# A change to a kernel

A Trainium2 kernel in raw Bass. Each change is traced through the code before it is run; then its result is given, and at the end why.

## The inputs

From the reference program:

~~~python
D_MODEL = 1024
BATCH = 1
SEQ = 512
DEPTH = 1
MEM_LEN = 256
CONV_W = 512
CONV_WIDTH = 3
ATT_HEADS = 8
ATT_DH = 64
ATT_W = ATT_HEADS * ATT_DH
MOBA_BLOCK = 256
MOBA_TOPK = 3
Q_CHUNK = 16
MEM_HEADS = 4
MEM_DH = 128
MEM_W = MEM_HEADS * MEM_DH
NUM_BUCKETS = 32
MAX_EXACT = NUM_BUCKETS // 2
MAX_DISTANCE = 1024
D_FF = 2816
FFN_CONV_WIDTH = 3
N_BRANCHES = 3
RMS_EPS = 1e-6
NEG = -1e30
IN_SPLITS = [CONV_W, CONV_W, CONV_W, ATT_W, ATT_W, ATT_W, MEM_W, D_MODEL, D_MODEL, D_MODEL]
IN_COLS = sum(IN_SPLITS)
IN_OFFSETS = list(np.cumsum(IN_SPLITS)[:-1])
SSD_EXPAND = 2
SSD_D_INNER = SSD_EXPAND * D_MODEL
SSD_HEAD_DIM = 64
SSD_N_HEADS = SSD_D_INNER // SSD_HEAD_DIM
SSD_N_GROUPS = 4
SSD_D_STATE = 128
SSD_CONV = 4
SSD_CHUNK = 128
SSD_CONV_DIM = SSD_D_INNER + 2 * SSD_N_GROUPS * SSD_D_STATE
ATT_HEAD_DIM = 64
ATT_N_HEADS = D_MODEL // ATT_HEAD_DIM
ATT_N_KV = 4
ATT_WINDOW = 128
ATT_BLOCK = 128
ATT_SCALE = ATT_HEAD_DIM ** -0.5
ROPE_THETA = 500000.0
MOE_TOP_K = 2
def setup_inputs(seed=0):
    out = dict(first_inputs(seed))
    for name, value in second_inputs(seed + 1).items():
        if name != "x":
            out[name + "_2"] = value
    return out
def setup_inputs(seed=0):
    import zlib
    import numpy as np
    out = dict(_drawn_inputs(seed))
    spreads = {}
    factors = {'g_mem': 5.799,
     'b_gate': 8.0,
     'ffn_conv_b': 5.062,
     'norm1_g_2': 5.168,
     'conv_b_2': 4.745,
     'ssd_norm_g_2': 6.269,
     'q_norm_g_2': 8.0,
     'k_norm_g_2': 8.0,
     'sinks_2': 64.0,
     'norm2_g_2': 4.455,
     'b_router_group_2': 8.0,
     'b_router_expert_2': 8.0,
     'd_skip_2': 32.673}
    for name, (base, spread) in spreads.items():
        noise = np.random.default_rng([zlib.crc32(name.encode()), seed]).standard_normal(out[name].shape)
        drawn = base * np.exp(spread * noise) if base else spread * noise
        out[name] = __import__('jax').numpy.asarray(drawn.astype(out[name].dtype))
    for name, factor in factors.items():
        out[name] = (out[name] * factor).astype(out[name].dtype)
    return out
~~~

## The kernel

This version passes the check below. Parts that the changes do not touch are left out, as marked.

~~~python
import math
from contextlib import ExitStack
import numpy as np
import concourse.bass as bass
from concourse import mybir
F32 = mybir.dt.float32
I32 = mybir.dt.int32
ACT = mybir.ActivationFunctionType
ALU = mybir.AluOpType
AX = mybir.AxisListType.X
NEG = -1e30
EPS = 1e-6
CAP = 32
# ... lines 14 to 36 left out
ROW, NROW = offsets(ROWS)
CS, NCS = offsets(CST)
class Lane:
# ... lines 40 to 42 left out
    def wait(self, *toks):
        for t in toks:
# ... lines 45 to 49 left out
            sem, value = t
            if self.seen.get(id(sem), 0) < value:
                self.seen[id(sem)] = value
                self.ops.append(lambda e, s=sem, v=value: e.wait_ge(s, v))
    def do(self, fn, *toks, inc=True):
        self.wait(*toks)
        if not inc:
            self.ops.append(fn)
            return None
        self.n += 1
        self.ops.append(lambda e: fn(e).then_inc(self.sem, 1))
        return (self.sem, self.n)
    def dma(self, out, in_, *toks, how=None):
        k, m = self.dma_n % len(self.dma_sems), self.dma_n // len(self.dma_sems)
        self.dma_n += 1
        sem = self.dma_sems[k]
        if m:
            self.wait((sem, 16 * m))
        self.wait(*toks)
        fn = how or (lambda e: e.dma_start(out, in_))
        self.ops.append(lambda e: fn(e).then_inc(sem, 16))
        return (sem, 16 * (m + 1))
    def pending(self):
        out = [(self.sem, self.n)] if self.n else []
        for k, s in enumerate(self.dma_sems):
# ... lines 75 to 81 left out
class Body(Lane):
    def wait(self, *toks):
        for t in toks:
# ... lines 85 to 89 left out
            sem, value = t
            if self.seen.get(id(sem), 0) < value:
                self.seen[id(sem)] = value
                self.ops.append(lambda e, i, s=sem, v=value: self.until(e, s, i * self.gain[id(s)] + v))
    def until(self, e, sem, value):
        e.wait_ge(sem, value)
        if self.rest:
            e.sem_inc(self.rest, 1)
    def do(self, fn, *toks, inc=True):
        self.wait(*toks)
        if not inc:
            self.ops.append(lambda e, i: fn(e))
            return None
        self.n += 1
        self.ops.append(lambda e, i: fn(e).then_inc(self.sem, 1))
        return (self.sem, self.n)
    def dma(self, out, in_, *toks, how=None):
        sem = self.dma_sems[self.dma_n]
        self.dma_n += 1
        self.wait(*toks)
        fn = how or (lambda e, i: e.dma_start(out, in_))
        self.ops.append(lambda e, i: fn(e, i).then_inc(sem, 16))
        return (sem, 16)
class Ring:
    def __init__(self, n):
        self.free, self.i = [[] for _ in range(n)], 0
    def take(self):
        k = self.i % len(self.free)
        self.i += 1
        toks = self.free[k]
        assert toks is not None, "a place is taken before it was given back"
        self.free[k] = None
        return k, toks
    def give(self, k, *toks):
        self.free[k] = list(toks)
def zipped(a, b, na=1, nb=1):
    live = [(a, na), (b, nb)]
    while live:
        for g in list(live):
            for _ in range(g[1]):
                if next(g[0], StopIteration) is StopIteration:
                    live.remove(g)
                    break
def two_layers(nc, dram, out):
    ctx = ExitStack()
    with ctx:
        def sem(name):
# ... lines 137 to 143 stand in the diff
        def snap():
            return PE.pending() + DV.pending() + AC.pending() + PO.pending()
        def area(off, n):
            return AR[:, off:off + n]
        def cut(ap, a):
            return ap.rearrange("p (a b) -> p a b", a=a)
        top = [0]
        def alloc(n):
            top[0] += n
# ... lines 153 to 159 stand in the diff
        XN = cut(area(MGo, 4096), 4)
        stat_at = [0]
        def col(n):
            stat_at[0] += n
            assert stat_at[0] <= 560
            return AR[:, STo + stat_at[0] - n:STo + stat_at[0]]
        def cp(name, j=0, n=1):
            o = COL[name][0] + j
            return CP[:, o:o + n]
        def cc(name):
            return CC[:, CS[name][0]:CS[name][0] + CS[name][1]]
        def rr(name):
            return RR[:, ROW[name][0]:ROW[name][0] + ROW[name][1]]
        ident = cc("ident")
        def bank():
            k, toks = banks.take()
            return PS[:, k, :], toks, k
        def mm(o, l, r, start, stop, *toks, inc=False):
            return PE.do(lambda e: e.matmul(o, l, r, start=start, stop=stop), *toks, inc=inc)
        def tr(o, i, *toks, inc=False):
            return PE.do(lambda e: e.transpose(o, i, ident), *toks, inc=inc)
        def act(o, i, f, *toks, **kw):
            return AC.do(lambda e: e.activation(o, i, f, **kw), *toks)
        def ts(o, i, s1, s2, op0, op1, *toks, lane=None):
            return (lane or DV).do(lambda e: e.tensor_scalar(o, i, s1, s2, op0, op1), *toks)
        def ts1(o, i, s1, op0, *toks, lane=None):
            return (lane or DV).do(lambda e: e.tensor_scalar(o, i, s1, None, op0), *toks)
        def tt(o, a, b, op, *toks, lane=None):
            return (lane or DV).do(lambda e: e.tensor_tensor(o, a, b, op), *toks)
        def stt(o, a, s, b, op0, op1, *toks):
            return DV.do(lambda e: e.scalar_tensor_tensor(out=o, in0=a, scalar=s, in1=b, op0=op0, op1=op1), *toks)
        def cpy(o, i, *toks, lane=None):
# ... lines 192 to 198 stand in the diff
            return w, SP.dma(w, dram["wpack"][SLOT[name]], *toks), k
        t_x = [SP.dma(X[:, i, :], dram["x"][128 * i:128 * i + 128, :]) for i in range(4)]
        t_cp = AC.dma(CP, dram["cols"])
        t_cc = AC.dma(CC, dram["consts"])
        t_rr = AC.dma(RR, dram["rows"].to_broadcast([128, NROW]))
        t_ws = AC.dma(WS, dram["wsmall"])
        half = cc("half")
        def rstd(ss, n, width, *toks):
            a = ts(ss, ss, 1.0 / width, EPS, ALU.mult, ALU.add, *toks, lane=PO)
            return tt(ss, ss, half[:, 0:n], ALU.pow, a, t_cc, lane=PO)
        def norm_t(src, n, g, dst, xn, toks):
            ss = col(n)
# ... lines 211 to 227 left out
        def tile_t(w, wt, kt, c, rhs, n, toks):
            b, bt, bk = bank()
            for k in range(kt):
                p = mm(b[:, 0:n], w[:, k, c:c + 128], rhs[:, k, 0:n], k == 0, k == kt - 1, bt, wt, toks,
                       inc=(k == kt - 1))
            return b, p, bk
# ... lines 234 to 259 left out
        AT, QT, KT, QM = (cut(area(f + 2048 * i, 2048), 4) for i in range(4))
        VV = cut(area(f + 8192, 2048), 4)
# ... lines 262 to 266 left out
        GT = cut(area(f + 17920, 1024), 2)
# ... lines 268 to 276 left out
        b, bt, bk = bank()
# ... lines 278 to 285 left out
        def proj_t(name, dst, rhs, n, toks, lanes=(AC, DV)):
# ... lines 287 to 301 left out
        w, wt, wk = wload("v")
        t_v = []
# ... lines 304 to 311 left out
        w, wt, wk = wload("mv")
# ... lines 313 to 324 left out
        def attention_1():
# ... lines 326 to 375 left out
            for h in range(4):
# ... lines 377 to 406 left out
                for k in range(2):
                    p = mm(b, MV[:, k, 128 * h:128 * h + 128], PT[:, k, :], k == 0, k == 1, bt, ev, t_mv,
                           inc=(k == 1))
# ... lines 410 to 414 left out
        mg_done = [[] for _ in range(8)]
        gt_free = [[t_bv], [t_bv]]
        gt_i = [0]
        def gated(k, bias, w, wt, c, y, first):
            b, p, bk = tile_t(w, wt, 8, c, HT, 512, t_ht_now)
            g = gt_i[0] % 2
            gt_i[0] += 1
# ... lines 422 to 427 stand in the diff
                banks.give(yk, m)
                gt_free[g] = [m]
            else:
                m = tt(GT[:, g, :], GT[:, g, :], yb, ALU.mult, a, yp)
                banks.give(yk, m)
                m = tt(MG[:, k, :], MG[:, k, :], GT[:, g, :], ALU.add, m, mg_done[k])
                gt_free[g] = [m]
            mg_done[k] = [m]
            return p, yp
        def branch_1(yname, gname, bi, src, toks, first):
            wy, wyt, wyk = wload(yname)
            wy = cut(wy, 4)
            for s in range(2):
                w, wt, wk = wload(f"{gname}{s}")
# ... lines 442 to 449 stand in the diff
        t_ht_now = t_ht
        u_done = [None] * 4
        a_done = [None] * 4
        def dense_1():
            tc = proj_t("cc", CCB, HT, 512, t_ht + [mem_read])
            yield
            w, wt, wk = wload("cv")
# ... lines 457 to 468 left out
            w, wt, wk = wload("cb")
            for j in range(4):
                b, p, bk = tile_t(cut(w, 8), wt, 8, 128 * j, HT, 512, t_ht)
                m = tt(AT[:, j, :], AT[:, j, :], b, ALU.mult, p, a_done[j])
                banks.give(bk, m)
                a_done[j] = m
                yield
            wring.give(wk, p)
# ... lines 477 to 483 stand in the diff
            pass
        def out_rows(names, toks):
            ws = [wload(n) for n in names]
            parts = []
# ... lines 488 to 497 left out
        free = snap()
# ... lines 499 to 547 left out
        DT, DA, ACU, EXA, DTE, CDE = (area(f + 128 * i, 128) for i in range(6))
        f += 768
        CB = area(f, 512)
        PV = area(f + 512, 512)
        BR = cut(area(f + 1024, 512), 4)
        XS = cut(area(f + 1536, 2048), 4)
# ... lines 554 to 563 stand in the diff
        h32 = lambda name: rr(name).unsqueeze(1).to_broadcast([128, 4, 32])
        wdt = cut(WS[:, 0:256], 8)
        b, bt, bk = bank()
        for i in range(4):
            for k in range(8):
                p = mm(b[:, 32 * i:32 * i + 32], HT[:, k, 128 * i:128 * i + 128], wdt[:, k, :], k == 0, k == 7,
                       bt, t_ws, t_ht, inc=(i == 3 and k == 7))
# ... lines 571 to 577 left out
        t_dt = m
# ... lines 579 to 583 left out
        b, bt, bk = bank()
# ... lines 585 to 592 left out
        t_acu, t_dec = c1, [c3, c4, c5]
# ... lines 594 to 601 left out
        for name, dst, base, out_ in (("bm", BT, 16, t_bt), ("cm", CT, 20, t_ct)):
            w, wt, wk = wload(name)
            for j in range(4):
                b, p, bk = tile_t(cut(w, 8), wt, 8, 128 * j, HT, 512, t_ht)
                m, s = conv_silu(b, p, base + j, dst[:, j, :], start)
                banks.give(bk, m)
                out_.append(s)
            wring.give(wk, p)
        b4 = lambda ap, c, g: ap[:, 32 * c + 8 * g:32 * c + 8 * g + 8].unsqueeze(2).to_broadcast([128, 8, 64])
# ... lines 611 to 634 stand in the diff
                q = tr(b[:, 128 * c:128 * c + 128], BT[:, g, 128 * c:128 * c + 128], bt, t_bt, inc=(c == 3))
            t_br = act(BR, cut(b, 4), ACT.Copy, q, grp_free)
            banks.give(bk, t_br)
            b, bt, bk = bank()
            for c in range(4):
                q = mm(b[:, 128 * c:128 * c + 128], BT[:, g, 128 * c:128 * c + 128],
# ... lines 641 to 659 stand in the diff
                               ACU[:, o:o + 1], 0.0, ALU.subtract, ALU.min, q, t_acu, eb_free[c % 2])
# ... lines 661 to 673 stand in the diff
                    q = mm(b, CT[:, g, 128 * c:128 * c + 128], PV, True, True, bt, t_pv, t_ct, inc=True)
# ... lines 675 to 750 stand in the diff
        m = cpy(pf, IA[:, 0:4], t_ps)
        v48 = lambda ap: ap.rearrange("p (i d) -> p i d", i=4)
        m = tt(v48(R1), pf.unsqueeze(2).to_broadcast([128, 4, 8]), cc("invf").unsqueeze(1).to_broadcast([128, 4, 8]),
# ... lines 754 to 765 left out
        t_cs = ts(COS, COS, -2.0, 1.0, ALU.mult, ALU.add, m)
        t_qk = []
        t_v = []
        for s, name in enumerate(("q0", "q1", "kv")):
            w, wt, wk = wload(name)
            for i in range(4):
# ... lines 772 to 774 left out
                else:
                    e = cpy(QKf[:, i, 1024:1280], b[:, 0:256], p, start)
                    t_v.append(cpy(VV[:, i, :], b[:, 256:512], p, start))
                    e = t_v[-1]
# ... lines 779 to 887 stand in the diff
        parts = out_rows(["oo0", "oo1"], mg_done)
        t_x3 = []
        for i, halves in enumerate(parts):
            for h, (b, p, bk) in enumerate(halves):
                m = tt(X[:, i, 512 * h:512 * h + 512], X[:, i, 512 * h:512 * h + 512], b, ALU.add, p)
# ... lines 893 to 903 stand in the diff
        dnr.free = [[start] for _ in range(6)]
        wexp = dram["wexp"]
        def eload(ring, places, width, lo, n):
# ... lines 907 to 912 left out
        ss = col(4)
# ... lines 914 to 929 left out
        b, bt, bk = bank()
# ... lines 931 to 937 left out
        GL = RL[:, :, 0:8]
        OG, VG = (area(f + 32 * i, 32).rearrange("p (i g) -> p i g", i=4) for i in range(2))
# ... lines 940 to 944 left out
        gm, gs, v1, v2, ix = col(4), col(4), col(4), col(4), col(4)
        m = red(gm, GL, ALU.max, m)
        m2 = tt(VG, GL, bc(gm, 8), ALU.subtract, m, start)
        a = act(VG, VG, ACT.Exp, m2)
        m2 = red(gs, VG, ALU.add, a)
        m2 = DV.do(lambda e: e.reciprocal(gs, gs), m2)
# ... lines 951 to 975 left out
        b, bt, bk = bank()
# ... lines 977 to 982 left out
        PO_ = EL
# ... lines 984 to 1000 left out
        BEF = area(HTo, 31 * 64).rearrange("p (b e) -> p b e", b=31)
        bef = col(31)
        q1 = DV.do(lambda e: e.tensor_tensor(BEF, incl.unsqueeze(1).to_broadcast([128, 31, 64]),
                                             cc("iob").unsqueeze(2).to_broadcast([128, 31, 64]), ALU.is_le), m, start)
        q1 = red(bef, BEF, ALU.add, q1)
        q1 = ts1(bef, bef, 63.0, ALU.min, q1)
# ... lines 1007 to 1012 left out
        m1 = tt(S1, PO_, row(cc("e32"), 64), ALU.add, c1, start)
        m2 = tt(S2, PO_, row(NB, 64), ALU.add, m, c1, start)
        m1 = tt(S1, S1, S2, ALU.subtract, m1, m2)
        m2 = ts1(PO_, PO_, CAP - 0.5, ALU.is_lt, m1)
        m1 = tt(S1, S1, PO_, ALU.mult, m2)
        m1 = tt(S1, S1, S2, ALU.add, m1)
# ... lines 1019 to 1024 left out
        t_z = PO.dma(dram["tab"].rearrange("(p c) o -> p (c o)", p=128), IA[:, 16:63], z)
# ... lines 1026 to 1036 left out
        after = snap()
        gur.free[5] = [after]
        def expert(wid, gus, dns, xb, t_xb, fr, xt, hs, hd, ye):
            ne = len(gus)
            ev = []
            for hf in range(2):
                b, bt, bk = bank()
                for k in range(4):
                    p = tr(b[:, 128 * k:128 * k + 128], xb[:, 512 * hf + 128 * k:512 * hf + 128 * k + 128], bt, t_xb,
                           inc=(k == 3))
                o = xt[:, 4 * hf:4 * hf + 4, :]
                e = act(o, cut(b, 4), ACT.Copy, p, fr["xt"]) if hf else cpy(o, cut(b, 4), p, fr["xt"])
                banks.give(bk, e)
# ... lines 1050 to 1061 stand in the diff
            banks.give(bk, m)
            b, bt, bk = bank()
            for q in range(2):
                p = tr(b[:, 128 * q:128 * q + 128], hs[:, 128 * q:128 * q + 128], bt, m, inc=(q == 1))
            fr["hs"] = [p]
            e = cpy(hd, cut(b[:, 0:256], 2), p, fr["hd"])
# ... lines 1068 to 1087 stand in the diff
            s = blk % 2
            fr = frs[s]
            gu, dn = [], []
            for j in range(4):
# ... lines 1092 to 1099 left out
            tok, asg = IA[:, 128 + blk:129 + blk], IA[:, 16 + blk:17 + blk]
            t_g = PO.dma(None, None, t_h2d, t_tok, fr["xb"], how=lambda e, xb=xb, tok=tok: e.indirect_dma_start(
                xb, None, dram["h2d"], bass.IndirectOffsetOnAxis(ap=tok, axis=0), bounds_check=511,
                oob_is_err=False))
# ... lines 1104 to 1111 stand in the diff
            fr["ye"] = [t_y]
            t_ya.append(t_y)
        outer = (PE, DV, AC, PO, SP)
        oend = [snap()]
# ... lines 1116 to 1118 left out
        for lane in inner:
            lane.gain, lane.rest = gain, None
        inner[3].rest, inner[4].rest = sem("rest_pool"), sem("rest_sp")
        PE, DV, AC, PO, SP = inner
        banks_outer, banks = banks, Ring(8)
# ... lines 1124 to 1131 left out
        DV.ops.append(lambda e, i: dyn_idx(e, i).then_inc(DVi.sem, 1))
        DV.ops.append(lambda e, i: dyn_tok(e, i).then_inc(DVi.sem, 1))
        DVi = DV
        t_ix = (DV.sem, 2)
# ... lines 1136 to 1142 left out
        t_gu, t_dn, ys = expert(128, [(gw, t_w1, 0)], [(dw, t_w2, 0)], XB[:, 0, :], t_g, fr,
                                cut(XT[:, 0, :], 8), HS[:, 0, :], cut(HD[:, 0, :], 2), YE[:, 0, :])
# ... lines 1145 to 1147 left out
        for lane in inner:
            if lane.n:
                gain[id(lane.sem)] = lane.n
            for q in lane.dma_sems:
                gain[id(q)] = 16
        ends = [(lane.sem, lane.n) for lane in inner if lane.n] + [(q, 16) for lane in inner for q in lane.dma_sems]
        PE, DV, AC, PO, SP = outer
        banks = banks_outer
# ... lines 1156 to 1167 left out
        for lane, body in zip(outer, inner):
            lane.wait(t_be, t_tok)
# ... lines 1170 to 1177 left out
        for lane in (SP, AC, PO):
            SP.wait(lane.pending())
# ... lines 1180 to 1268 left out
    put("kv", tiles(w2, qo + 1024, qo + 1536))
# ... lines 1270 to 1282 left out
    rows = _np.zeros((1, NROW), _np.float32)
# ... lines 1284 to 1297 left out
    ins, dram = {}, {}
# ... lines 1299 to 1301 left out
        dram[name] = nc.dram_tensor(f"in_{name}", a.shape, _mybir.dt.from_np(a.dtype), kind="ExternalInput").ap()
    for name, shape, dt in (("bvec", [8, 128, 640], F32), ("h2d", [512, 1024], F32), ("tab", [NSLOT, 1], I32),
                            ("ya", [1024, 1024], F32)):
        dram[name] = nc.dram_tensor(name, shape, dt, kind="Internal").ap()
# ... lines 1306 to 1310 left out
~~~

## The check

Each version is built for the chip and then run in the instruction-level simulator with its race detector on. The run must end, and the outputs must be finite and agree with the reference within bounds. A version can fail by a data race, a semaphore race, a deadlock, NaN or inf, wrong values, a read of memory that it has not written, or a refusal by the build. The simulator fills memory that was never written with NaN and refuses most reads of bytes that still belong to an earlier tile. The race detector takes semaphore waits and drains, with what follows from them, as order. Queue order serves between TensorE's matmuls and transposes, except in the row-tile case below; on another engine it does not order a compute instruction's write after an earlier compute instruction's read, whatever the distance. It also counts as data races, when nothing orders them, two engines on one PSUM bank and 32-partition quadrant, reads included; two matmuls from different row tiles of one tiling mode into one bank and quadrant; and two Pool instructions in which different Q7 cores both read or both write the same 16 partitions, the cores being counted from each operand's start partition. A wait on an engine's compute instruction covers its earlier compute instructions. Most reads of SBUF or PSUM bytes last written under another tensor's name are refused, padding included.

## Change 1, to the kernel above

~~~diff
--- before.py
+++ after.py
@@ -137,7 +137,7 @@
             return ctx.enter_context(nc.semaphore(name))
         PE, DV, AC, PO, SP = (Lane(sem("s_" + n), [sem(f"d_{n}{i}") for i in range(k)])
                               for n, k in (("pe", 0), ("dve", 0), ("act", 6), ("pool", 12), ("sp", 16)))
-        AR = ctx.enter_context(nc.sbuf_tensor("AR", [128, 52000], F32))
+        AR = ctx.enter_context(nc.sbuf_tensor("AR", [128, 52900], F32))
         IA = ctx.enter_context(nc.sbuf_tensor("IA", [128, 176], I32))
         PS = ctx.enter_context(nc.psum_tensor("PS", [128, 8, 512], F32))
         banks = Ring(8)
@@ -153,7 +153,7 @@
             return top[0] - n
         CPo, CCo, RRo, WSo, STo = (alloc(n) for n in (NCOL, NCS, NROW, 832, 560))
         CP, CC, RR, WS = area(CPo, NCOL), area(CCo, NCS), area(RRo, NROW), area(WSo, 832)
-        Xo, HTo, MGo, WRo = alloc(4096), alloc(4096), alloc(4096), alloc(16384)
+        Xo, HTo, MGo, WRo = alloc(4096), alloc(4096), alloc(4096), alloc(12288)
         GBo = alloc(1024)
         Fo = alloc(0)
         X, HT, MG, GB = cut(area(Xo, 4096), 4), cut(area(HTo, 4096), 8), cut(area(MGo, 4096), 8), area(GBo, 1024)
@@ -192,7 +192,7 @@
             return (lane or DV).do(lambda e: e.tensor_copy(o, i), *toks)
         def red(o, i, op, *toks, negate=False):
             return DV.do(lambda e: e.tensor_reduce(o, i, AX, op, negate=negate), *toks)
-        wring = Ring(4)
+        wring = Ring(3)
         def wload(name):
             k, toks = wring.take()
             w = AR[:, WRo + 4096 * k:WRo + 4096 * (k + 1)]
@@ -422,6 +422,7 @@
             kw = {} if bias is None else {"bias": bias}
             a = act(GT[:, g, :], b, ACT.Sigmoid, p, gt_free[g], **kw)
             banks.give(bk, a)
+            yield
             yb, yp, yk = y()
             if first:
                 m = tt(MG[:, k, :], GT[:, g, :], yb, ALU.mult, a, yp, mg_done[k])
@@ -442,8 +443,8 @@
                 w = cut(w, 8)
                 for j in range(4):
                     k = 4 * s + j
-                    p, yp = gated(k, cp("b_gate", 8 * bi + k), w, wt, 128 * j,
-                                  lambda: tile_t(wy, wyt, 4, 128 * k, src, 512, toks), first)
+                    p, yp = yield from gated(k, cp("b_gate", 8 * bi + k), w, wt, 128 * j,
+                                             lambda: tile_t(wy, wyt, 4, 128 * k, src, 512, toks), first)
                     yield
                 wring.give(wk, p)
             wring.give(wyk, yp)
@@ -477,7 +478,7 @@
             for k in range(8):
                 mg_done[k] = [mem_read, a_done[3], t_mt]
             yield from branch_1("yconv", "ga", 0, AT, a_done, True)
-        zipped(attention_1(), dense_1(), 2, 1)
+        zipped(attention_1(), dense_1(), 1, 1)
         for _ in branch_1("yattn", "gb", 1, QT, t_o1, False):
             pass
         for _ in branch_1("ymem", "gc", 2, QM, t_om, False):
@@ -554,10 +555,11 @@
         XD = cut(area(f + 3584, 2048), 4)
         XE = cut(area(f + 5632, 1024), 2)
         EB = cut(area(f + 6656, 2048), 2)
-        YT = cut(area(f + 8704, 8192), 16)
-        T1 = cut(area(f + 16896, 1024), 2)
-        T2 = area(f + 17920, 512)
-        SNG = GB[:, 0:512]
+        T1 = cut(area(f + 8704, 1024), 2)
+        ZB = cut(area(f + 9728, 1024), 2)
+        T2 = area(f + 10752, 512)
+        YT = cut(area(Fo + 16281, 8192), 16)
+        SNG = cut(GB, 2)
         BT, CT = cut(area(MGo, 2048), 4), cut(area(MGo + 2048, 2048), 4)
         start = snap()
         dtv = cut(DT, 4)
@@ -611,24 +613,50 @@
         h8 = lambda ap: ap.rearrange("p (h d) -> p h d", h=8)
         triu = cc("triu")
         t1_free, xe_free, eb_free = [start, start], [start, start], [start, start]
+        zb_free, sng_free = [start, start], [start, start]
         yt_done = []
         grp_free = start
+        def xs_rows(j, y, s, free, out_):
+            b, bt, bk = bank()
+            for c in range(4):
+                q = tr(b[:, 128 * c:128 * c + 128], y[:, 128 * c:128 * c + 128], bt, s, inc=(c == 3))
+            eb_free[j % 2] = [q]
+            e = cpy(XS[:, :, 128 * j:128 * j + 128], cut(b, 4), q, free)
+            banks.give(bk, e)
+            out_.append(e)
+        def finish(g, c, t1, o1, t_z, t_sn):
+            o1 = tt(t1, t1, ZB[:, c % 2, :], ALU.mult, t_z, o1)
+            ss = col(1)
+            a = act(ZB[:, c % 2, :], t1, ACT.Square, o1, accum_out=ss)
+            zb_free[c % 2] = [a]
+            r = rstd(ss, 1, 512, a)
+            o1 = stt(t1, t1, ss, SNG[:, g % 2, :], ALU.mult, ALU.mult, r, t_sn, a)
+            sng_free[g % 2] = [o1]
+            b, bt, bk = bank()
+            for j in range(4):
+                q = tr(b[:, 128 * j:128 * j + 128], t1[:, 128 * j:128 * j + 128], bt, o1, inc=(j == 3))
+            t1_free[c % 2] = [q]
+            e = act(YT[:, 4 * g:4 * g + 4, 128 * c:128 * c + 128], cut(b, 4), ACT.Copy, q, start)
+            banks.give(bk, e)
+            yt_done.append(e)
+        todo = None
         for g in range(4):
-            t_sn = PO.dma(SNG, dram["sng"][0:1, 512 * g:512 * g + 512].to_broadcast([128, 512]), grp_free)
+            t_sn = PO.dma(SNG[:, g % 2, :], dram["sng"][0:1, 512 * g:512 * g + 512].to_broadcast([128, 512]),
+                          sng_free[g % 2])
             w, wt, wk = wload(f"xs{g}")
             t_xs = []
+            held = None
             for j in range(4):
                 b, p, bk = tile_t(cut(w, 8), wt, 8, 128 * j, HT, 512, t_ht)
                 y = EB[:, j % 2, 0:512]
                 m, s = conv_silu(b, p, 4 * g + j, y, eb_free[j % 2])
                 banks.give(bk, m)
-                b, bt, bk = bank()
-                for c in range(4):
-                    q = tr(b[:, 128 * c:128 * c + 128], y[:, 128 * c:128 * c + 128], bt, s, inc=(c == 3))
-                eb_free[j % 2] = [q]
-                e = cpy(XS[:, :, 128 * j:128 * j + 128], cut(b, 4), q, grp_free)
-                banks.give(bk, e)
-                t_xs.append(e)
+                if held:
+                    xs_rows(*held)
+                held = (j, y, s, grp_free, t_xs)
+                if j == 0 and todo:
+                    finish(*todo)
+                    todo = None
             wring.give(wk, p)
             b, bt, bk = bank()
             for c in range(4):
@@ -641,19 +669,25 @@
                        CT[:, g, 128 * c:128 * c + 128], True, True, bt, t_bt, t_ct, inc=(c == 3))
             t_cb = tt(cut(CB, 4), cut(b, 4), triu.unsqueeze(1).to_broadcast([128, 4, 128]), ALU.mult, q, grp_free)
             banks.give(bk, t_cb)
-            t_xd = [tt(h8(XD[:, c, :]), h8(XS[:, c, :]), b4(DT, c, g), ALU.mult, t_xs, t_dt, grp_free)
-                    for c in range(4)]
             w, wt, wk = wload(f"z{g}")
             t_pv = None
             for c in range(4):
                 eb = EB[:, c % 2, :]
                 t_m = []
+                rows = []
                 for hh in range(2):
                     b, bt, bk = bank()
                     for h in range(4):
                         o = 32 * c + 8 * g + 4 * hh + h
                         q = mm(b[:, 128 * h:128 * h + 128], DA[:, o:o + 1].to_broadcast([128, 128]), triu, True,
                                True, bt, t_da, inc=(h == 3))
+                    rows.append((b, q, bk))
+                if held:
+                    xs_rows(*held)
+                    held = None
+                    t_xd = [tt(h8(XD[:, n, :]), h8(XS[:, n, :]), b4(DT, n, g), ALU.mult, t_xs, t_dt, grp_free)
+                            for n in range(4)]
+                for hh, (b, q, bk) in enumerate(rows):
                     for h in range(4):
                         o = 32 * c + 8 * g + 4 * hh + h
                         m = ts(eb[:, 512 * hh + 128 * h:512 * hh + 128 * h + 128], b[:, 128 * h:128 * h + 128],
@@ -661,13 +695,17 @@
                     banks.give(bk, m)
                     eh = eb[:, 512 * hh:512 * hh + 512]
                     a = act(eh, eh, ACT.Exp, m)
-                    m = tt(cut(eh, 4), cut(eh, 4), CB[:, 128 * c:128 * c + 128].unsqueeze(1)
-                           .to_broadcast([128, 4, 128]), ALU.mult, a, t_cb)
-                    t_m.append(m)
+                    t_m.append((eh, a))
                 if c < 3:
                     t_xe = tt(h8(XE[:, c % 2, :]), h8(XD[:, c, :]), b4(DTE, c, g), ALU.mult, t_xd, t_dec,
                               xe_free[c % 2])
+                t_m = [tt(cut(eh, 4), cut(eh, 4), CB[:, 128 * c:128 * c + 128].unsqueeze(1)
+                          .to_broadcast([128, 4, 128]), ALU.mult, a, t_cb) for eh, a in t_m]
                 zb, zp, zk = tile_r(cut(w, 8), wt, 8, HT, c, t_ht)
+                t_z = act(ZB[:, c % 2, :], zb, ACT.Silu, zp, zb_free[c % 2])
+                banks.give(zk, t_z)
+                if todo:
+                    finish(*todo)
                 t1 = T1[:, c % 2, :]
                 if c:
                     b, bt, bk = bank()
@@ -675,76 +713,52 @@
                     off_read = q
                     o1 = tt(h8(t1), h8(b), b4(EXA, c, g), ALU.mult, q, t_dec, t1_free[c % 2])
                     banks.give(bk, o1)
+                t_cs = None
+                if c < 3:
+                    bs, bst, bsk = bank()
+                    t_cs = mm(bs, BR[:, c, :], XE[:, c % 2, :], True, True, bst, t_br, t_xe, inc=True)
+                    xe_free[c % 2] = [t_cs]
                 b, bt, bk = bank()
                 for h in range(8):
                     q = mm(b[:, 64 * h:64 * h + 64], eb[:, 128 * h:128 * h + 128], XD[:, c, 64 * h:64 * h + 64],
                            True, True, bt, t_m, t_xd, inc=(h == 7))
                 eb_free[c % 2] = [q]
+                if c < 3:
+                    if c == 0:
+                        t_pv = cpy(PV, bs, t_cs, grp_free)
+                    else:
+                        m = tt(h8(PV), h8(PV), b4(CDE, c, g), ALU.mult, t_pv, off_read, t_dec)
+                        t_pv = tt(PV, PV, bs, ALU.add, m, t_cs)
+                    banks.give(bsk, t_pv)
                 if c:
                     o1 = tt(t1, t1, b, ALU.add, q, o1)
                 else:
                     o1 = cpy(t1, b, q, t1_free[0])
                 banks.give(bk, o1)
-                t_cs = []
-                if c < 3:
-                    b, bt, bk = bank()
-                    q = mm(b, BR[:, c, :], XE[:, c % 2, :], True, True, bt, t_br, t_xe, inc=True)
-                    xe_free[c % 2] = [q]
-                    if c == 0:
-                        t_pv = cpy(PV, b, q, grp_free)
-                    else:
-                        m = tt(h8(PV), h8(PV), b4(CDE, c, g), ALU.mult, t_pv, off_read, t_dec)
-                        t_pv = tt(PV, PV, b, ALU.add, m, q)
-                    banks.give(bk, t_pv)
                 d8 = rr("d_skip")[:, 8 * g:8 * g + 8].unsqueeze(2).to_broadcast([128, 8, 64])
-                m = tt(h8(T2), h8(XS[:, c, :]), d8, ALU.mult, t_xs, t_rr, start)
+                m = tt(h8(T2), h8(XS[:, c, :]), d8, ALU.mult, t_xs, t_rr, start, lane=DV)
                 o1 = tt(t1, t1, T2, ALU.add, m, o1)
-                a = act(T2, zb, ACT.Silu, zp, o1)
-                banks.give(zk, a)
-                o1 = tt(t1, t1, T2, ALU.mult, a, o1)
-                ss = col(1)
-                a = act(T2, t1, ACT.Square, o1, accum_out=ss)
-                r = rstd(ss, 1, 512, a)
-                o1 = stt(t1, t1, ss, SNG, ALU.mult, ALU.mult, r, t_sn, a)
-                b, bt, bk = bank()
-                for j in range(4):
-                    q = tr(b[:, 128 * j:128 * j + 128], t1[:, 128 * j:128 * j + 128], bt, o1, inc=(j == 3))
-                t1_free[c % 2] = [q]
-                e = act(YT[:, 4 * g:4 * g + 4, 128 * c:128 * c + 128], cut(b, 4), ACT.Copy, q, start)
-                banks.give(bk, e)
-                yt_done.append(e)
+                todo = (g, c, t1, o1, t_z, t_sn)
             wring.give(wk, zp)
             grp_free = snap()
-        GT = cut(area(Fo + 768 + 1536, 1024), 2)
-        gt_free[0] = gt_free[1] = grp_free
-        mg_done = [[grp_free] for _ in range(8)]
-        for s in range(2):
-            wg, wgt, wgk = wload(f"gs{s}")
-            for u in range(2):
-                wy, wyt, wyk = wload(f"so{2 * s + u}")
-                wy = cut(wy, 16)
-                for j in range(2):
-                    k = 4 * s + 2 * u + j
-                    p, yp = gated(k, None, cut(wg, 8), wgt, 128 * (2 * u + j),
-                                  lambda: tile_t(wy, wyt, 16, 128 * j, YT, 512, yt_done), True)
-                wring.give(wyk, yp)
-            wring.give(wgk, p)
+        finish(*todo)
         start = snap()
         f = Fo
+        QKf = cut(area(f, 5120), 4)
         QK = area(f, 5120).rearrange("p (i h d) -> p i h d", i=4, h=20)
-        QKf = cut(area(f, 5120), 4)
+        OT = cut(area(f, 4096), 8)
         QT = cut(area(f + 5120, 4096), 8)
         KT = cut(area(f + 9216, 1024), 2)
         VV = cut(area(f + 10240, 1024), 4)
-        GT = cut(area(f + 11264, 1024), 2)
-        LB = cut(area(f + 12288, 1792), 2)
-        PTT = cut(area(f + 14080, 1792), 2)
-        MKo = area(f + 15872, 896)
-        COS, SIN, R1, R2 = (area(f + 16768 + 32 * i, 32) for i in range(4))
-        TA, TB, TC = (area(f + 16896 + 640 * i, 640) for i in range(3))
-        SQ = area(f + 12288, 1280)
-        OT = cut(area(f, 4096), 8)
+        LB = cut(area(f + 11264, 1792), 2)
+        PTT = cut(area(f + 13056, 1792), 2)
+        MKo = area(f + 14848, 896)
+        COS, SIN, R1, R2 = (area(f + 15744 + 32 * i, 32) for i in range(4))
+        TA, TB, TC = (area(f + 13056 + 160 * i, 160) for i in range(3))
+        SQ = area(f + 11264, 1280)
+        GT = SNG
         gt_free[0] = gt_free[1] = start
+        mg_done = [[start] for _ in range(8)]
         t_mk2 = PO.dma(MKo, dram["mask2"], start)
         t_ps = PO.dma(IA[:, 0:4], dram["pos"])
         pf = col(4)
@@ -779,109 +793,137 @@
                 banks.give(bk, e)
                 t_qk.append(e)
             wring.give(wk, p)
-        sq_done = start
-        qn = []
-        for i in range(4):
-            a = act(SQ, QKf[:, i, :], ACT.Square, t_qk, sq_done)
-            ss = col(20)
-            m = red(ss, SQ.rearrange("p (h d) -> p h d", h=20), ALU.add, a)
-            sq_done = [m]
-            r = rstd(ss, 20, 64, m)
-            m = tt(QK[:, i, :, :], QK[:, i, :, :], ss.unsqueeze(2).to_broadcast([128, 20, 64]), ALU.mult, r)
-            m = tt(QK[:, i, 0:16, :], QK[:, i, 0:16, :], rr("q_g").unsqueeze(1).to_broadcast([128, 16, 64]),
-                   ALU.mult, m)
-            m = tt(QK[:, i, 16:20, :], QK[:, i, 16:20, :], rr("k_g").unsqueeze(1).to_broadcast([128, 4, 64]),
-                   ALU.mult, m)
-            qn.append(m)
-        v4 = lambda ap: ap.rearrange("p (i h d) -> p i h d", i=4, h=20)
-        cs = lambda ap: v48(ap).unsqueeze(2).to_broadcast([128, 4, 20, 8])
-        for i in range(4):
-            va = TA[:, 160 * i:160 * i + 160].rearrange("p (h d) -> p h d", h=20)
-            vb = TB[:, 160 * i:160 * i + 160].rearrange("p (h d) -> p h d", h=20)
-            vc = TC[:, 160 * i:160 * i + 160].rearrange("p (h d) -> p h d", h=20)
-            ci = COS[:, 8 * i:8 * i + 8].unsqueeze(1).to_broadcast([128, 20, 8])
-            si = SIN[:, 8 * i:8 * i + 8].unsqueeze(1).to_broadcast([128, 20, 8])
-            q1, q2 = QK[:, i, :, 0:8], QK[:, i, :, 8:16]
-            a1 = tt(va, q2, si, ALU.mult, qn[i], t_cs, start)
-            a2 = tt(vb, q1, si, ALU.mult, qn[i], start)
-            a3 = tt(vc, q2, ci, ALU.mult, qn[i], start)
-            a4 = tt(q1, q1, ci, ALU.mult, a2)
-            a5 = tt(q1, q1, va, ALU.subtract, a4, a1)
-            qn[i] = tt(q2, vb, vc, ALU.add, a3, a2)
-        t_qt = []
-        for t in range(10):
-            b, bt, bk = bank()
+        def dense_2():
+            for s in range(2):
+                wg, wgt, wgk = wload(f"gs{s}")
+                for u in range(2):
+                    wy, wyt, wyk = wload(f"so{2 * s + u}")
+                    wy = cut(wy, 16)
+                    for j in range(2):
+                        k = 4 * s + 2 * u + j
+                        p, yp = yield from gated(k, None, cut(wg, 8), wgt, 128 * (2 * u + j),
+                                                 lambda: tile_t(wy, wyt, 16, 128 * j, YT, 512, yt_done), True)
+                        yield
+                    wring.give(wyk, yp)
+                wring.give(wgk, p)
+        def attention_2():
+            sq_done = start
+            qn = []
             for i in range(4):
-                p = tr(b[:, 128 * i:128 * i + 128], QKf[:, i, 128 * t:128 * t + 128], bt, qn[i], inc=(i == 3))
-            dst = QT[:, t, :] if t < 8 else KT[:, t - 8, :]
-            e = cpy(dst, b, p, start) if t % 2 else act(dst, b, ACT.Copy, p, start)
-            banks.give(bk, e)
-            t_qt.append(e)
-        qk_read = p
-        l_free, pt_free2 = [sq_done, sq_done], [start, start]
+                a = act(SQ, QKf[:, i, :], ACT.Square, t_qk, sq_done)
+                ss = col(20)
+                m = red(ss, SQ.rearrange("p (h d) -> p h d", h=20), ALU.add, a)
+                sq_done = [m]
+                r = rstd(ss, 20, 64, m)
+                m = tt(QK[:, i, :, :], QK[:, i, :, :], ss.unsqueeze(2).to_broadcast([128, 20, 64]), ALU.mult, r)
+                m = tt(QK[:, i, 0:16, :], QK[:, i, 0:16, :], rr("q_g").unsqueeze(1).to_broadcast([128, 16, 64]),
+                       ALU.mult, m)
+                m = tt(QK[:, i, 16:20, :], QK[:, i, 16:20, :], rr("k_g").unsqueeze(1).to_broadcast([128, 4, 64]),
+                       ALU.mult, m)
+                va, vb, vc = (x.rearrange("p (h d) -> p h d", h=20) for x in (TA, TB, TC))
+                ci = COS[:, 8 * i:8 * i + 8].unsqueeze(1).to_broadcast([128, 20, 8])
+                si = SIN[:, 8 * i:8 * i + 8].unsqueeze(1).to_broadcast([128, 20, 8])
+                q1, q2 = QK[:, i, :, 0:8], QK[:, i, :, 8:16]
+                a1 = tt(va, q2, si, ALU.mult, m, t_cs, start)
+                a2 = tt(vb, q1, si, ALU.mult, m, start)
+                a3 = tt(vc, q2, ci, ALU.mult, m, start)
+                a4 = tt(q1, q1, ci, ALU.mult, a2)
+                a5 = tt(q1, q1, va, ALU.subtract, a4, a1)
+                m = tt(q2, vb, vc, ALU.add, a3, a2)
+                qn.append([a5, m])
+                yield
+            t_qt = []
+            for t in (8, 0, 1, 2, 3, 9, 4, 5, 6, 7):
+                b, bt, bk = bank()
+                for i in range(4):
+                    p = tr(b[:, 128 * i:128 * i + 128], QKf[:, i, 128 * t:128 * t + 128], bt, qn[i], inc=(i == 3))
+                dst = QT[:, t, :] if t < 8 else KT[:, t - 8, :]
+                e = cpy(dst, b, p, start) if t % 2 else act(dst, b, ACT.Copy, p, start)
+                banks.give(bk, e)
+                t_qt.append(e)
+            qk_read = p
+            l_free, pt_free2 = [qn, qn], [qn, qn]
+            m3 = lambda ap: ap.rearrange("p (n k) -> p n k", k=256)
+            def scores(pos):
+                t, lo, kp, s = pos // 2, 64 * (pos % 2), pos // 8, pos % 2
+                L = LB[:, s, :]
+                nm, rs = col(4), col(4)
+                scored = []
+                for half_ in range(2):
+                    b, bt, bk = bank()
+                    o = 0
+                    for n in ((0, 1), (2, 3))[half_]:
+                        w_ = 128 if n == 0 else 256
+                        k0 = 0 if n == 0 else 128 * (n - 1)
+                        p = mm(b[:, o:o + w_], QT[lo:lo + 64, t, 128 * n:128 * n + 128],
+                               KT[lo:lo + 64, kp, k0:k0 + w_], True, True, bt, t_qt, inc=(n % 2 == 1))
+                        o += w_
+                    lo_, hi_ = (0, 384) if half_ == 0 else (384, 896)
+                    a = stt(L[:, lo_:hi_], b[:, 0:hi_ - lo_], 0.125, MKo[:, lo_:hi_], ALU.mult, ALU.add, p, t_mk2,
+                            l_free[s])
+                    banks.give(bk, a)
+                    scored.append(a)
+                m1 = red(nm[:, 0:1], L[:, 0:128], ALU.max, scored)
+                m2 = red(nm[:, 1:4], m3(L[:, 128:896]), ALU.max, scored)
+                m = ts(nm, nm, rr("sinks")[:, pos:pos + 1], -1.0, ALU.max, ALU.mult, m1, m2, t_rr)
+                xs = []
+                for n in range(4):
+                    lo_, hi_ = (0, 128) if n == 0 else (128 + 256 * (n - 1), 128 + 256 * n)
+                    xs.append(act(L[:, lo_:hi_], L[:, lo_:hi_], ACT.Exp, m, bias=nm[:, n:n + 1],
+                                  accum_out=rs[:, n:n + 1]))
+                xs.append(act(nm, nm, ACT.Exp, m, xs, bias=rr("sinks")[:, pos:pos + 1]))
+                m = tt(rs, rs, nm, ALU.add, xs)
+                m = DV.do(lambda e, rs=rs: e.reciprocal(rs, rs), m)
+                d1 = ts1(L[:, 0:128], L[:, 0:128], rs[:, 0:1], ALU.mult, m)
+                d2 = tt(m3(L[:, 128:896]), m3(L[:, 128:896]), rs[:, 1:4].unsqueeze(2).to_broadcast([128, 3, 256]),
+                        ALU.mult, m, lane=PO)
+                return [d1, d2]
+            def values(pos, ready):
+                t, lo, kp, s = pos // 2, 64 * (pos % 2), pos // 8, pos % 2
+                kv = 2 * kp + pos % 2
+                L = LB[:, s, :]
+                ev = []
+                for half_ in range(2):
+                    b, bt, bk = bank()
+                    lo_, n_ = (0, 3) if half_ == 0 else (384, 4)
+                    for u in range(n_):
+                        p = tr(b[:, 128 * u:128 * u + 128], L[:, lo_ + 128 * u:lo_ + 128 * u + 128], bt, ready,
+                               inc=(u == n_ - 1))
+                    e = act(PTT[:, s, lo_:lo_ + 128 * n_], b[:, 0:128 * n_], ACT.Copy, p, pt_free2[s])
+                    banks.give(bk, e)
+                    ev.append(e)
+                l_free[s] = [p]
+                yield
+                b, bt, bk = bank()
+                for n in range(4):
+                    srcs = [(0, 0)] if n == 0 else [(n - 1, 128 + 256 * (n - 1)), (n, 256 + 256 * (n - 1))]
+                    for u, (kb, o) in enumerate(srcs):
+                        p = mm(b[lo:lo + 64, 128 * n:128 * n + 128], VV[:, kb, 64 * kv:64 * kv + 64],
+                               PTT[:, s, o:o + 128], u == 0, u == len(srcs) - 1, bt, ev, t_v, inc=(n == 3))
+                pt_free2[s] = [p]
+                e = cpy(OT[lo:lo + 64, t, :], b[lo:lo + 64, :], p, qk_read)
+                banks.give(bk, e)
+                t_o2.append(e)
+            ready = scores(0)
+            yield
+            for pos in range(16):
+                nxt = scores(pos + 1) if pos < 15 else None
+                yield from values(pos, ready)
+                ready = nxt
         t_o2 = []
-        m3 = lambda ap: ap.rearrange("p (n k) -> p n k", k=256)
-        for pos in range(16):
-            t, lo, kp, s = pos // 2, 64 * (pos % 2), pos // 8, pos % 2
-            kv = 2 * kp + pos % 2
-            L = LB[:, s, :]
-            nm, rs, mx = col(4), col(4), None
-            scored = []
-            for half_ in range(2):
-                b, bt, bk = bank()
-                o = 0
-                for n in ((0, 1), (2, 3))[half_]:
-                    w_ = 128 if n == 0 else 256
-                    k0 = 0 if n == 0 else 128 * (n - 1)
-                    p = mm(b[:, o:o + w_], QT[lo:lo + 64, t, 128 * n:128 * n + 128], KT[lo:lo + 64, kp, k0:k0 + w_],
-                           True, True, bt, t_qt[t], t_qt[8 + kp], inc=(n % 2 == 1))
-                    o += w_
-                lo_, hi_ = (0, 384) if half_ == 0 else (384, 896)
-                a = stt(L[:, lo_:hi_], b[:, 0:hi_ - lo_], 0.125, MKo[:, lo_:hi_], ALU.mult, ALU.add, p, t_mk2,
-                        l_free[s])
-                banks.give(bk, a)
-                scored.append(a)
-            m1 = red(nm[:, 0:1], L[:, 0:128], ALU.max, scored)
-            m2 = red(nm[:, 1:4], m3(L[:, 128:896]), ALU.max, scored)
-            m = ts(nm, nm, rr("sinks")[:, pos:pos + 1], -1.0, ALU.max, ALU.mult, m1, m2, t_rr)
-            xs = []
-            for n in range(4):
-                lo_, hi_ = (0, 128) if n == 0 else (128 + 256 * (n - 1), 128 + 256 * n)
-                xs.append(act(L[:, lo_:hi_], L[:, lo_:hi_], ACT.Exp, m, bias=nm[:, n:n + 1],
-                              accum_out=rs[:, n:n + 1]))
-            xs.append(act(nm, nm, ACT.Exp, m, xs, bias=rr("sinks")[:, pos:pos + 1]))
-            m = tt(rs, rs, nm, ALU.add, xs)
-            m = DV.do(lambda e, rs=rs: e.reciprocal(rs, rs), m)
-            d1 = ts1(L[:, 0:128], L[:, 0:128], rs[:, 0:1], ALU.mult, m)
-            d2 = tt(m3(L[:, 128:896]), m3(L[:, 128:896]), rs[:, 1:4].unsqueeze(2).to_broadcast([128, 3, 256]),
-                    ALU.mult, m)
-            ev = []
-            for half_ in range(2):
-                b, bt, bk = bank()
-                lo_, n_ = (0, 3) if half_ == 0 else (384, 4)
-                for u in range(n_):
-                    p = tr(b[:, 128 * u:128 * u + 128], L[:, lo_ + 128 * u:lo_ + 128 * u + 128], bt, d1, d2,
-                           inc=(u == n_ - 1))
-                e = act(PTT[:, s, lo_:lo_ + 128 * n_], b[:, 0:128 * n_], ACT.Copy, p, pt_free2[s])
-                banks.give(bk, e)
-                ev.append(e)
-            l_free[s] = [p]
-            b, bt, bk = bank()
-            for n in range(4):
-                srcs = [(0, 0)] if n == 0 else [(n - 1, 128 + 256 * (n - 1)), (n, 256 + 256 * (n - 1))]
-                for u, (kb, o) in enumerate(srcs):
-                    p = mm(b[lo:lo + 64, 128 * n:128 * n + 128], VV[:, kb, 64 * kv:64 * kv + 64],
-                           PTT[:, s, o:o + 128], u == 0, u == len(srcs) - 1, bt, ev, t_v, inc=(n == 3))
-            pt_free2[s] = [p]
-            e = cpy(OT[lo:lo + 64, t, :], b[lo:lo + 64, :], p, qk_read)
-            banks.give(bk, e)
-            t_o2.append(e)
+        zipped(dense_2(), attention_2(), 1, 2)
         for s in range(2):
             wg, wgt, wgk = wload(f"gt{s}")
             wy, wyt, wyk = wload(f"ao{s}")
             for j in range(4):
-                p, yp = gated(4 * s + j, None, cut(wg, 8), wgt, 128 * j,
-                              lambda: tile_t(cut(wy, 8), wyt, 8, 128 * j, OT, 512, t_o2), False)
+                step = gated(4 * s + j, None, cut(wg, 8), wgt, 128 * j,
+                             lambda: tile_t(cut(wy, 8), wyt, 8, 128 * j, OT, 512, t_o2), False)
+                while True:
+                    try:
+                        next(step)
+                    except StopIteration as end:
+                        p, yp = end.value
+                        break
             wring.give(wgk, p)
             wring.give(wyk, yp)
         t_gb = PO.dma(GB, dram["gains"][2:3, :].to_broadcast([128, 1024]), snap())
@@ -893,11 +935,11 @@
                 banks.give(bk, m)
                 t_x3.append(m)
         start = snap()
-        GUs = [WRo + 4096 * k for k in range(4)] + [Fo, HTo]
-        DNs = [Fo + 4096 + 2048 * k for k in range(6)]
+        GUs = [WRo + 4096 * k for k in range(5)] + [HTo]
+        DNs = [WRo + 20480 + 2048 * k for k in range(6)]
         XB = cut(area(MGo, 2048), 2)
         XT = cut(area(MGo + 2048, 2048), 2)
-        f = Fo + 16384
+        f = WRo + 32768
         HS, HD, YE = cut(area(f, 512), 2), cut(area(f + 512, 512), 2), cut(area(f + 1024, 2048), 2)
         gur, dnr = Ring(6), Ring(6)
         gur.free = [[start] for _ in range(5)] + [None]
@@ -1050,12 +1092,15 @@
                 ev.append(e)
             fr["xb"] = [p]
             b, bt, bk = bank()
-            for k in range(8):
-                for j in range(ne):
-                    w = cut(gus[j][0], 8)
-                    p = mm(b[wid * j:wid * j + wid, :], xt[:, k, wid * j:wid * j + wid], w[:, k, :], k == 0, k == 7,
-                           bt, ev, gus[j][1], inc=(k == 7 and j == ne - 1))
-            t_gu = p
+            t_gu, t_dn = [], []
+            pairs = [range(ne)[j:j + 2] for j in range(0, ne, 2)]
+            for pair in pairs:
+                for k in range(8):
+                    for j in pair:
+                        w = cut(gus[j][0], 8)
+                        p = mm(b[wid * j:wid * j + wid, :], xt[:, k, wid * j:wid * j + wid], w[:, k, :], k == 0,
+                               k == 7, bt, ev, gus[j][1], inc=(k == 7 and j == pair[-1]))
+                t_gu += [p] * len(pair)
             fr["xt"] = [p]
             a = act(hs, b[:, 0:256], ACT.Silu, p, fr["hs"])
             m = tt(hs, hs, b[:, 256:512], ALU.mult, a)
@@ -1068,20 +1113,24 @@
             banks.give(bk, e)
             ys = []
             b2 = [bank() for _ in range(2)]
+            for pair in pairs:
+                for hf in range(2):
+                    b, bt, bk = b2[hf]
+                    for q in range(2):
+                        for j in pair:
+                            w = cut(dns[j][0], 2)
+                            p = mm(b[wid * j:wid * j + wid, :], hd[:, q, wid * j:wid * j + wid],
+                                   w[:, q, 512 * hf:512 * hf + 512], q == 0, q == 1, bt, e, dns[j][1],
+                                   inc=(q == 1 and j == pair[-1]))
+                t_dn += [p] * len(pair)
             for hf in range(2):
                 b, bt, bk = b2[hf]
-                for q in range(2):
-                    for j in range(ne):
-                        w = cut(dns[j][0], 2)
-                        p = mm(b[wid * j:wid * j + wid, :], hd[:, q, wid * j:wid * j + wid],
-                               w[:, q, 512 * hf:512 * hf + 512], q == 0, q == 1, bt, e, dns[j][1],
-                               inc=(q == 1 and j == ne - 1))
                 o = ye[:, 512 * hf:512 * hf + 512]
                 y = act(o, b, ACT.Copy, p, fr["ye"]) if hf else cpy(o, b, p, fr["ye"])
                 banks.give(bk, y)
                 ys.append(y)
             fr["hd"] = [p]
-            return t_gu, p, ys
+            return t_gu, t_dn, ys
         t_ya = []
         frs = [{n: after for n in ("xb", "xt", "hs", "hd", "ye")} for _ in range(2)]
         for blk in range(16):
@@ -1104,8 +1153,8 @@
             t_gu, t_dn, ys = expert(CAP, gu, dn, xb, t_g, fr, cut(XT[:, s, :], 8), HS[:, s, :],
                                     cut(HD[:, s, :], 2), YE[:, s, :])
             for j in range(4):
-                gur.give(gu[j][2], t_gu)
-                dnr.give(dn[j][2], t_dn)
+                gur.give(gu[j][2], t_gu[j])
+                dnr.give(dn[j][2], t_dn[j])
             t_y = PO.dma(None, None, ys, t_tab, how=lambda e, s=s, asg=asg: e.indirect_dma_start(
                 dram["ya"], bass.IndirectOffsetOnAxis(ap=asg, axis=0), YE[:, s, :], None, bounds_check=1023,
                 oob_is_err=False))
~~~

### Trace

1. Hunks in order.
- AR grows from 52000 to 52900 fp32 per partition.
- WR shrinks from 16384 to 12288 words, so GBo and Fo move down by 4096, and `wring = Ring(3)`.
- `gated` becomes a generator with a yield between gate and y. `branch_1` uses `yield from`, and `zipped(attention_1(), dense_1(), 1, 1)`.
- SSD: T1, ZB, T2 and YT are placed anew, and SNG becomes two halves of GB.
- `xs_rows` and `finish` are deferred through `held` and `todo`. The PV update moves earlier and silu goes to ZB.
- The second-layer map is new: GT = SNG, and TA/TB/TC are reused per row block.
- `dense_2` is zipped with `attention_2`, scores run one position ahead, and one multiply moves to Pool.
- GUs, DNs and f are rebased on WRo.
- `expert` works in pairs and returns token lists, which the ring gives use.

2. Space. AR is 52900·4 = 211600 B and IA is 176·4 = 704 B, together 212304 B. The Trainium skill's SBUF page gives about 208 KiB usable, so about 500 B remain. YT ends at Fo+16281+8192 = Fo+24473. Fo is NCOL+NCS+NROW+832+560+12288+12288+1024, so the three table widths must sum to at most 1435. Their definitions are left out. The old layout ended at WRo+36864 in 52000, which allowed 1456, so nothing printed contradicts a fit.

3. Does a three-slot `wring` meet a held slot? In `branch_1`, wy takes a, the gates take b (given back), then c (given back), then a is given. In `dense_2`, wg takes a, wy takes b, then c, then a is given before the next wg. The ao loop takes a,b then c,a. SSD holds one at a time. The printed users close. Weights held in the left-out part of `attention_1` cannot be counted.

4. The yield in `gated`: `banks.give(bk, a)` precedes it, so no bank stays held there. The y lambda reads k and j while its owner is suspended, so both keep their values. `gt_free[g]` is updated before the next gated step.

5. SSD xs rows. At j=2, `conv_silu` writes EB[0] under eb_free[0], set by xs_rows(0) at j=1. At j=3, EB[1] has xs_rows(1). After the loop held is j=3 in EB[1]. At c=0 the exponent buffer is EB[0], whose free token is from xs_rows(2), and xs_rows(3) runs before c=1 writes EB[1]. t_xd is built after all four t_xs entries exist. Closed.

6. `finish`. At c=1, t_z writes ZB[1], then finish(c=0) reads ZB[0] and T1[0]. At c=2, zb_free[0] and t1_free[0] come from that call. At the next g, j=0 finishes c=3 and clears todo; c=0 then has both places from c=2. Could T2 at c+1 overwrite a word still being read by o1 of c? `o1 = tt(t1, t1, ZB[:, c % 2, :], ALU.mult, t_z, o1)` makes DVE wait on that o1 before the next T2 write. SNG at g=2 waits sng_free[0], last set during g=1. Closed.

7. PV: `m = tt(h8(PV), ..., t_pv, off_read, t_dec)` waits for the matmul that reads PV, and bs and b are different banks. XE[0] at c=2 waits on c=0's t_cs. `grp_free` is snapped with one finish outstanding, but that finish touches only T1, ZB, SNG, YT and a new column, all with their own tokens.

8. Second-layer map relative to Fo: QK 0–5120, QT to 9216, KT to 10240, VV to 11264, LB to 13056, PTT to 14848, MK to 15744, COS to R2 to 15872. YT starts at 16281, so `dense_2` can read it alongside. TA is reused for each i: the q_g multiply waits on this i's DVE multiply, issued after the last i's a5, which covers it. SQ lies in LB and TA/TB/TC in PTT, and both rings start from qn. OT over QK waits `qk_read`. MG over BT/CT waits start, taken after the last finish.

9. Scores ahead: scores(pos+1) writes the LB slot freed by values(pos-1), already issued. The Pool multiply waits on the reciprocal, which waited on all ACT writes. Its operands are SBUF starting at partition 0, legal for Pool. PE waits for both d1 and d2. Closed.

10. `expert`: four experts give pairs (0,1),(2,3), and t_gu and t_dn have four entries. Each expert writes its own quadrant, so per the Trainium skill's PSUM page a start flag clears only that quadrant's bits. For ne=1 the pair is range(0,1), with one gate increment and two down increments, as before. Both evacuations wait on the last p. Closed.

11. Expert weight places. Old: `[WRo + 4096 * k for k in range(4)] + [Fo, HTo]` covered WRo to WRo+16384, then skipped GB at WRo+16384..17408 and resumed at Fo. New: `WRo + 4096 * k for k in range(5)` covers WRo to WRo+20480. GB now sits at WRo+12288..13312, the first 1024 words of place 3 (WRo+12288..16384). Is GB still live then?

12. `t_gb = PO.dma(GB, dram["gains"][2:3, :]...)` loads a gain row of 1024 before the out projection. The residual updates into X follow, then `start = snap()`, then the rings. Between the load and start no printed line reads GB, and the last norm needs the finished X, so its gain reads are issued after start, in the left-out lines about `ss = col(4)`. The old map fits this: it spared GB.

13. What holds the load of place 3? Its tokens are `[start]` from `gur.free = [[start] for _ in range(5)] + [None]`. start covers the GB load but not later norm reads. Place 5, HT, is None until `gur.free[5] = [after]`. That barred place plus the assertion in `take` makes sense when the first five places are loaded before routing ends, and `eload` is defined just ahead of the norm. A load into place 3 then has no wait on the DVE reads of GB.

14. Could something unseen order it? The body of `eload`, any early calls and the lane of the h2d store are left out. If every load were issued from SP after an h2d store waiting on the norm, the waits would order them. The None placeholder speaks against this. DNs span WRo+20480..32768, and HS/HD/YE end at WRo+35840, without overlap.

15. Weighing. The SSD, attention and pair rewrites close on their tokens. The one open fault is GB inside gate place 3, whose free token predates the gain's last reader. If the prefetch is early as the ring suggests, expert weights are written over the gain while VectorE may read it. The race detector would report that before values matter. The forecast is a data race, with the left-out issue point of the loads as the remaining doubt.

Verdict before the run: it fails with a data race (chance of passing: 24 in 100).

### Result

The version failed with a data race.

~~~text
RaceCondition: Single-core race (core 0)
READ(AR) without proper synchronization with prior op WRITE(AR) that updates d_sp8 to 80, but this READ only waited on d_sp8 >= 64. The prior op is SDMA packets on HWDGE queue of SP (qSPDynamicHW) engines 0,1,2,3,4,5,6,7,8,9,10,11,12,13,14,15 (#72 on engine 0).
Prior Instruction I-252 :  SP DMACopy wait:S[d_sp8]>=64 out=[dt.float32@AR_set+27403:[[52900, 128], [1, 4096]]] in=[dt.float32@in_wexp_set+2359296:[[6144, 128], [1, 4096]]] queue=qSPDynamicHW mode=Copy oob_is_err=True cce_op=AluOpType.bypass single_packet=False ant_dge_precooked=True  update:S[d_sp8]+=16
Current Instruction I-9693 : DVE TensorScalarPtr wait:S[d_pool9]>=32 out=[dt.float32@AR_set+11019:[[52900, 128], [1, 1024]]] in=[dt.float32@AR_set+2827:[[52900, 128], [1, 1024]], dt.float32@AR_set+2669:[[52900, 128], [1, 1]], dt.float32@AR_set+27403:[[52900, 128], [1, 1024]]] op0=AluOpType.mult reverse0=False op1=AluOpType.mult reverse1=False apply_transpose=False is_tensor_scalar_addr=False is_scalar_tensor_tensor=True is_tensor_tensor_scan=False negate_second_output=False  update:S[s_dve]++1
~~~

## Trying a fix

Steps 11 to 13 found it: the `d_sp8` DMA I-252 fills place 3, 4096 words from 27403. DVE I-9693 reads its 1024-word gain at the same 27403, which is `GBo`. The repair must make the `GUs` map skip `GB` again.

~~~diff
--- before.py
+++ after.py
@@ -936,9 +936,9 @@
                 t_x3.append(m)
         start = snap()
-        GUs = [WRo + 4096 * k for k in range(5)] + [HTo]
-        DNs = [WRo + 20480 + 2048 * k for k in range(6)]
+        GUs = [WRo + 4096 * k for k in range(3)] + [Fo, Fo + 4096, HTo]
+        DNs = [Fo + 8192 + 2048 * k for k in range(6)]
         XB = cut(area(MGo, 2048), 2)
         XT = cut(area(MGo + 2048, 2048), 2)
-        f = WRo + 32768
+        f = Fo + 20480
         HS, HD, YE = cut(area(f, 512), 2), cut(area(f + 512, 512), 2), cut(area(f + 1024, 2048), 2)
         gur, dnr = Ring(6), Ring(6)
~~~

Places 0 to 2 end at `GBo`, and every later place starts at `Fo` or above, or in HT, so no weight load touches the gain. `HTo` is 6923 by the message, so `Fo` is 28427, `f` 48907, and YE ends at 51979 of 52900. The new `f` equals the old layout's, WRo+33792. The remaining risk is a left-out fixed address or a fault in the pairwise `expert` that the race hid. Both look small. Chance of passing: 88 in 100.

The patched version passed the check.

The printed places show that the gain and the gate weights no longer share words, and the pass shows that the race is gone; the patched version was not run on a chip. "The repair must make the `GUs` map skip `GB` again" is too strict: a wait on the last gain read before the load of place 3 would also order the two, at the price of a later load. The patch cures the fault by placement, adds no wait, and gives up no prefetch and no other part of the change.

## Why change 1 failed

The deciding rule comes from the check: a DMA's write and VectorE's read of the same words need an order that follows from semaphore waits or drains. A place's free token `[start]` covers the GB load, but not the gain read that comes after `start`. Before the change the four WR places stopped at GB and the next began at Fo, so no such order was needed. A chip could be harmed too: the code lets the copy land before the gain is read, giving weights as gains (not run).

The trace in hindsight. The forecast was right. Steps 11 to 13 decided it. Steps 12 to 14 rested on left-out lines, namely the norm's GB read and the body and calls of `eload`; the result settles that doubt, since the copy had no order with the read. Step 2's table sum is also settled: X at 2827 gives 2827−832−560 = 1435, exactly its limit, so YT ends at 52900. Step 7 is false in "touches only T1, ZB, SNG, YT and a new column": `finish` also takes a PSUM bank by `b, bt, bk = bank()`, which carries its own token, so its closing stands.

To carry over. When a ring's places are moved, check which live buffer lies under each place and whether the waits of the first write there, by the place's free token or otherwise, cover that buffer's last reader, not just its load.
